# A change to a kernel

A Trainium2 kernel in raw Bass. Each change is traced through the code before it is run; then its result is given, and at the end why.

## The inputs

From the reference program:

~~~python
D_MODEL = 1024
BATCH = 1
SEQ = 256
DEPTH = 1
N_MOD = 6
EPS = 1e-6
GM_CHUNK = 128
GM_HEAD = 128
GM_GROUPS = D_MODEL // GM_HEAD
GM_WIDTH = GM_GROUPS * GM_HEAD
SSM_INNER = 2 * D_MODEL
SSM_HEAD_DIM = 64
SSM_HEADS = SSM_INNER // SSM_HEAD_DIM
SSM_GROUPS = 8
SSM_STATE = 128
SSM_CONV = 4
SSM_CHUNK = 128
CONV_DIM = SSM_INNER + 2 * SSM_GROUPS * SSM_STATE
D_FF = 4 * D_MODEL
IN_SIZES = (GM_WIDTH, GM_WIDTH, SSM_INNER, CONV_DIM, SSM_HEADS, D_MODEL, D_MODEL)
IN_WIDTH = sum(IN_SIZES)
DEPTH_2 = 2
N_MIXERS = 3
D_FF_2 = 2816
LN_EPS = 1e-5
DEEPNORM_ALPHA = (2 * DEPTH_2) ** 0.25
DEEPNORM_BETA = (8 * DEPTH_2) ** -0.25
A_HEADS = 8
A_HEAD_DIM = D_MODEL // A_HEADS
MOBA_BLOCK = 256
MOBA_TOPK = 3
MOBA_Q_CHUNK = 32
REL_BUCKETS = 32
REL_MAX_EXACT = REL_BUCKETS // 2
REL_MAX_DIST = 128
POOL_WINDOWS = (2, 4, 8, 16)
POOL_GROUP = D_MODEL // len(POOL_WINDOWS)
C_HEADS = 4
C_HEAD_DIM = D_MODEL // C_HEADS
C_CONV = 4
C_CHUNK = 64
_drawn_inputs = setup_inputs
def setup_inputs(seed=0):
    out = dict(first_inputs(seed))
    for name, value in second_inputs(seed + 1).items():
        if name != "x":
            out[name + "_2"] = value
    return out
def setup_inputs(seed=0):
    import zlib
    import numpy as np
    out = dict(_drawn_inputs(seed))
    spreads = {}
    factors = {'b_mod': 3.4,
     'gm_norm_w': 22.004,
     'gm_bs': 4.761,
     'conv_b': 8.0,
     'd_skip': 6.682,
     'ssm_norm_w': 6.571,
     'rel_bias_2': 4.799}
    for name, (base, spread) in spreads.items():
        noise = np.random.default_rng([zlib.crc32(name.encode()), seed]).standard_normal(out[name].shape)
        drawn = base * np.exp(spread * noise) if base else spread * noise
        out[name] = jnp.asarray(drawn.astype(out[name].dtype))
    for name, factor in factors.items():
        out[name] = (out[name] * factor).astype(out[name].dtype)
    return out
~~~

## The kernel

This version passes the check below. Parts that the changes do not touch are left out, as marked.

~~~python
import concourse.bass as bass
from concourse import mybir
from contextlib import ExitStack
F32 = mybir.dt.float32
F32R = mybir.dt.float32r
ACT = mybir.ActivationFunctionType
ALU = mybir.AluOpType
AX = mybir.AxisListType
P = 128
T = 256
TT = T // P
D = 1024
# ... lines 13 to 27 left out
SSM_GROUPS = 8
CONV = 4
WINDOWS = (2, 4, 8, 16)
MASKED = -1e30
# ... lines 32 to 47 left out
def with_mod(panels):
    rows = []
    for n, panel in enumerate(panels):
# ... lines 51 to 79 left out
INDEX = {s[0]: n for n, s in enumerate(STAGES)}
# ... lines 81 to 96 left out
AT = {panel: n for n, panel in enumerate(DENSE)}
MOD_ORDER = [j for name, j, p in PLAN if name == "mod" and p == 0]
def previous_groups():
    holder, before_it = {}, {}
    for stage, g, p in DENSE:
        if p == 0:
            for h, bank in enumerate(PLAN_BANKS[stage, g]):
                before_it[stage, g, h] = holder.get(bank)
            for h, bank in enumerate(PLAN_BANKS[stage, g]):
# ... lines 106 to 115 left out
PAIRS = 2 * SSM_GROUPS
# ... lines 117 to 129 left out
def two_blocks(nc, panels, x_in, c_in, cols_in, heads_in, ws_in, bs_in, wdt_in, rel_in, onehot_in, inv_in,
               skew, out):
    ctx = ExitStack()
    with ctx:
        def sb(name, shape, dt=F32, stack=ctx):
            return stack.enter_context(nc.sbuf_tensor(name, shape, dt))
# ... lines 136 to 143 left out
        ident_r = sb("ident_r", [P, P], F32R)
        never = sb("never", [P, P], F32R)
# ... lines 146 to 151 left out
        phase = ExitStack()
        H = sb("H", [P, KD, 2, T], F32R, phase)
# ... lines 154 to 156 left out
        z_t = sb("z_t", [P, 16, T], F32, phase)
        gate_a = sb("gate_a", [P, KD, T], F32, phase)
# ... lines 159 to 163 left out
        gate_b = sb("gate_b", [P, KD, T], F32, phase)
# ... lines 165 to 171 left out
        MX = sb("MX", [P, KD, 2, T], F32R, phase)
# ... lines 173 to 178 left out
        onehot = sb("onehot", [33, BIAS_COLS], F32, early)
        wdt = sb("wdt", [P, KD, 32], F32, early)
        sb("over_xbc1", [P, 4 * T - KD - HEADS - BIAS_COLS - 32 * KD], F32, early)
        mod_row = sb("mod_row", [P, 4 * CHUNK], F32, early)
        sb("over_xbc4", [P, 4, T], F32, early)
        ws = sb("ws", [P, KD, P], F32, early)
        sb("over_xbc6", [P, 4, T], F32, early)
        bs = sb("bs", [33, KD * P], F32, early)
        early.close()
        xbc = sb("xbc", [P, 32, T], F32, phase)
        tri = sb("tri", [P, P], F32, phase)
        heads = sb("heads", [P, 2, 32], F32, phase)
        c_r = sb("c_r", [P, KD, COPY], F32, phase)
        cb = sb("cb", [P, 2, 3 * P], F32, phase)
        wdt_r = sb("wdt_r", [P, KD, 2, 32], F32R, phase)
        dtv = sb("dtv", [P, 5, TT, 32], F32, phase)
# ... lines 195 to 200 stand in the diff
        yb_stack.close()
        second = ExitStack()
        sb("H_again", [P, KD, 2, T], F32, second)
        near = sb("near", [P, HEADS, T], F32, second)
        mlp = ExitStack()
        HH = sb("HH", [P, 32, 2, T], F32R, mlp)
        mlp.close()
        attn = ExitStack()
        qk = sb("qk", [P, 16, T], F32, attn)
        AO = sb("AO", [P, KD, 2, T], F32R, attn)
        v_tok = sb("v_tok", [P, TT, D], F32, attn)
        probs = sb("probs", [P, 4, 3 * P], F32, attn)
        probs_t = sb("probs_t", [P, 4, 3 * P], F32, attn)
        sm = sb("sm", [P, HEADS, 8], F32, attn)
        attn.close()
        pooling = ExitStack()
# ... lines 217 to 226 left out
        banks = ctx.enter_context(nc.psum_tensor("banks", [P, 2 * BANKS, CHUNK], F32))
        def sem(name):
            return ctx.enter_context(nc.semaphore(name))
        loaded = [sem(f"panel_loaded_{r}") for r in range(RAW)]
        panel_hi, panel_lo, half_used = sem("panel_hi"), sem("panel_lo"), sem("half_used")
        taken, activated = sem("banks_taken"), sem("activated")
        operand_hi, operand_lo = sem("operand_hi"), sem("operand_lo")
        first_bank_done = sem("first_bank_done")
        half_taken = {name: sem(f"{name}_taken") for name in GROUP_ORDER}
        bank_done, bank_x = sem("bank_done"), sem("bank_x")
        act_step = sem("act_step")
        vec_step = sem("vec_step")
        S = {n: sem(n) for n in (
            "x_loaded params_loaded c_loaded late_loaded consts_ready c_silu c_zero "
            "v_folded x_folded rel_hi rel_split v_log mod_used mod_summed mod_rowed mod_turned mod_taken ws_loaded dt_got silu_done mix_sum "
            "norm_whole stat_log mean_sum x_early squares stat_sums stat_var stat_root stat_mean norm_part norm_centred norm_y norm_hi norm_lo norm_x "
# ... lines 243 to 249 stand in the diff
            "pt_done pt_copied o_done o_hi o_lo "
            "pool_hi pool_lo pool_f pads_clear pool_block pool_kept pool_y_hi pool_y_lo inv_loaded x_stored").split()}
        block = ctx.enter_context(nc.Block())
        xb = XS[:, :, 0, :]
        sq = XS[:, :, 1, :]
        ev8 = ev[:, :, :, :].rearrange("p a b t -> p (a b) t")
        def mod_bank(j):
            k = MOD_ORDER.index(j)
            return MOD_AT[k % 2 if k < 4 else 0]
        def decay(n):
            flat = ev[:, :, :, :].rearrange("p a b t -> p (a b t)")
            return flat[:, n % 2 * 6 * P:(n % 2 + 1) * 6 * P]
        def mod_rows(j):
            k = MOD_ORDER.index(j)
            if k == len(MOD_ORDER) - 1:
                return part[:, :, :].rearrange("p a t -> p (a t)")
# ... lines 266 to 357 left out
        def _(sp):
# ... lines 359 to 383 left out
            for g in range(4):
                sp.wait_ge(S["norm_x"], KD * 5 + 2 * (g + 1))
                two = slice(2 * g, 2 * g + 2)
                sp.dma_start(out[:, two, :], xb[:, two, :]).then_inc(S["x_stored"], 16)
            sp.wait_ge(S["x_stored"], 64)
        @block.gpsimd
        def _(pool):
# ... lines 391 to 395 left out
            pool.memset(tri[:, :], 1.0).then_inc(S["consts_ready"], 1)
# ... lines 397 to 399 left out
            pool.affine_select(out=tri[:, :], in_=tri[:, :], compare_op=ALU.is_ge, fill=0.0,
                               base=0, pattern=[[1, P]], channel_multiplier=-1).then_inc(S["consts_ready"], 1)
            pool.wait_ge(S["consts_ready"], 7)
            pool.memset(rel[32:33, :], MASKED).then_inc(S["rel_masked"], 1)
# ... lines 404 to 418 left out
            pool.tensor_copy(bs_r[:, :], bs[:, :]).then_inc(S["bs_rounded"], 1)
            pool.wait_ge(S["bs_rounded"], 2)
            pool.tensor_tensor(bs_r[32:33, :], bs[32:33, :], bs_r[32:33, :], ALU.subtract).then_inc(S["bs_split"], 1)
            pool.wait_ge(S["bs_split"], 1)
            pool.wait_ge(S["squares"], 2 * KD)
            pool.tensor_tensor(sq[:, 0:4, :], sq[:, 0:4, :], sq[:, 4:8, :], ALU.add).then_inc(S["v_folded"], 1)
            pool.wait_ge(S["v_folded"], 1)
            pool.tensor_tensor(sq[:, 0:2, :], sq[:, 0:2, :], sq[:, 2:4, :], ALU.add).then_inc(S["v_folded"], 1)
            def gating(m):
                pool.wait_ge(S["y_skip"], m + 1)
                pool.tensor_tensor(xbc[:, m, :], xbc[:, m, :], z_t[:, m, :], ALU.mult).then_inc(S["y_gated"], 1)
            def y_lo(g):
                two = slice(2 * g, 2 * g + 2)
                pool.wait_ge(S["y_hi"], g + 1)
                pool.tensor_tensor(YB[:, two, 1, :], xbc[:, two, :], YB[:, two, 0, :], ALU.subtract)\
                    .then_inc(S["y_lo"], 1)
            for n in range(PAIRS):
                if n >= 2:
                    gating(n - 2)
# ... lines 438 to 445 stand in the diff
            gating(PAIRS - 1)
            for g in range(4, SSM_GROUPS):
                y_lo(g)
            pool.wait_ge(half_used, 2 * FIRST_PANEL[INDEX["out"]])
            row = HEADS * BIAS_COLS - 1
            skewed = skew.rearrange("q n -> (q n)")[P - 1:P - 1 + P * row].rearrange("(q n) -> q n", n=row)
            for h in range(HEADS):
                pool.dma_start(near[:, h, :], skewed[:, h * BIAS_COLS:h * BIAS_COLS + T]).then_inc(S["near_loaded"], 16)
            def add_first_group(n):
                k = n - 2
                done = BANKS * SUMMED_AHEAD.index(NORMED[k])
                pool.wait_ge(taken, FIRST_GROUP[INDEX[NORMED[k]]] + 1)
                pool.wait_ge(S["squares"], KD * n + BANKS)
                pool.wait_ge(S["stat_sums"], n)
                total = part[:, :, :]
                for b in range(1, 5):
# ... lines 462 to 465 left out
                    pool.tensor_tensor(total, XS[:, 0, :, :] if b == 1 else total, XS[:, b, :, :], ALU.add)\
# ... lines 467 to 470 left out
            for i in range(6):
# ... lines 472 to 479 left out
                for m in range(KD if i < 5 else 0):
                    at = COLS["ln_b"] + KD * i + m
                    pool.tensor_scalar(xb[:, m, :], xb[:, m, :], cols[:, at:at + 1], None, ALU.add)\
                        .then_inc(S["norm_x"], 1)
        @block.tensor
        def _(pe):
# ... lines 486 to 566 left out
            def plan_half(q, half, operand, ready=None):
# ... lines 568 to 570 left out
                for h, bank in enumerate(PLAN_BANKS[stage, g]):
# ... lines 572 to 641 left out
            def keep_busy(n, bank):
                for _ in range(n):
                    pe.matmul(banks[:, bank, 0:T], ident_r[:, :], never[:, :].unsqueeze(1).to_broadcast([P, 2, P]),
# ... lines 645 to 656 left out
            def bias_rows(first, n):
                for h in range(first, first + n):
# ... lines 659 to 661 left out
                    pe.matmul(to, rel_r[:, 0, h:h + 1].to_broadcast([33, P]), onehot_r[:, :], start=True, stop=False)
                    pe.matmul(to, rel_r[:, 1, h:h + 1].to_broadcast([33, P]), onehot_r[:, :], start=False, stop=True)\
# ... lines 664 to 703 left out
            def v_mixed(j):
# ... lines 705 to 710 left out
                pe.matmul(whole, ones_r[:, :], biases.unsqueeze(2).to_broadcast([33, 2, TT, P]), start=True, stop=False)
# ... lines 712 to 716 left out
            def running_sums():
                a_v = dtv[:, 3, :, :]
                pe.wait_ge(S["dt_a"], 1)
                pe.wait_ge(S["sgu_y"], 4)
                pe.matmul(banks[:, 5, 0:32], tri[:, :], a_v[:, 0, :], start=True, stop=True)
                pe.matmul(banks[:, 5, 32:64], ones[:, :], a_v[:, 0, :], start=True, stop=False)
                pe.matmul(banks[:, 5, 32:64], tri[:, :], a_v[:, 1, :], start=False, stop=True)
                for rows in (slice(0, 32), slice(32, 64)):
                    pe.matmul(banks[rows, 6, 0:P], a_v[:, 0, :], tri[:, :], start=True, stop=True)
                    second = banks[rows, 6, P:3 * P].rearrange("q (a i) -> q a i", a=2)
                    pe.matmul(second, a_v[:, 0, :], ones[:, :].unsqueeze(1).to_broadcast([P, 2, P]), start=True, stop=False)
                    last = pe.matmul(second, a_v[:, 1, :], tri[:, :].unsqueeze(1).to_broadcast([P, 2, P]),
# ... lines 729 to 771 left out
            B = xbc[:, 16:24, :]
            C = xbc[:, 24:32, :]
            def scores_and_tokens(g):
                if g:
                    pe.wait_ge(S["cb_copied"], g)
                if g >= 2:
                    pe.wait_ge(S["y_var"], g - 1)
                pe.matmul(banks[:, 3, 0:T], B[:, g, 0:P], C[:, g, :], start=True, stop=True)
                pe.matmul(banks[:, 3, T:3 * P], B[:, g, P:T], C[:, g, P:T], start=True, stop=True)\
                    .then_inc(S["cb_done"], 1)
                if g:
                    pe.wait_ge(S["xdt_done"], 2 * g)
                for t in range(TT):
                    for m in range(2):
                        last = pe.transpose(banks[:, 4, (2 * t + m) * P:(2 * t + m + 1) * P],
                                            xbc[:, 2 * g + m, t * P:t * P + P], ident[:, :])
                last.then_inc(S["xt_done"], 1)
            def decay_rows(n):
                for r in range(2):
                    if n:
# ... lines 792 to 801 stand in the diff
                pe.wait_ge(S["m_done"], n + 1)
                pe.wait_ge(S["xdt_done"], 2 * (g + 1))
                if n:
                    pe.wait_ge(S["y_skip"], n)
                m_of = decay(n)
                for r in range(2):
                    to = banks[HP * r:HP * r + HP, 7, 0:T]
                    cut = slice((n % 2 * 2 + r) * HP, (n % 2 * 2 + r + 1) * HP)
                    pe.matmul(to, xdt(g, 0)[:, cut], m_of[:, r * 3 * P:r * 3 * P + T], start=True, stop=False)
                    last = pe.matmul(to[:, P:T], xdt(g, 1)[:, cut], m_of[:, r * 3 * P + T:(r + 1) * 3 * P],
                                     start=False, stop=True)
                last.then_inc(S["y_done"], 1)
            def group_sums(g):
                pe.wait_ge(S["y_sq"], 2 * (g + 1))
                if g:
                    pe.wait_ge(S["y_var"], g)
                for m in range(2):
# ... lines 819 to 824 left out
            pe.wait_ge(S["never_set"], 1)
            pe.wait_ge(S["pick_set"], 1)
            pe.wait_ge(S["mod_taken"], 12)
            pe.wait_ge(S["silu_done"], SSM_GROUPS - 1)
            for n in range(PAIRS):
                if n == 8:
                    pe.wait_ge(S["silu_done"], SSM_GROUPS)
# ... lines 832 to 836 left out
                if n % 2 and n >= 3:
                    pe.wait_ge(S["cb_copied"], n // 2 + 1)
# ... lines 839 to 842 left out
            for q in range(AT["branch_ssm", 0, 0], len(DENSE)):
# ... lines 844 to 847 left out
                if q == AT["branch_ssm", 0, 0]:
                    group_sums(SSM_GROUPS - 1)
# ... lines 850 to 970 left out
        def _(act):
            def split(q, r, sl, turn, behind=None, halves=(0, 1)):
                for half in halves:
# ... lines 974 to 977 left out
                    act.activation(w_hi[:, sl, w], raw[:, r, w], ACT.Copy).then_inc(panel_hi, 1)
# ... lines 979 to 992 left out
            def round_into(dest, blocks=BANKS):
                view = dest[:, :, 0, :].rearrange("p (g b) t -> p g b t", b=blocks)
                def post(s, g, G):
                    act.wait_ge(taken, FIRST_GROUP[s] + g + 1)
                    act.activation(view[:, g, :, :], ev[:, G, 0:blocks, :], ACT.Copy).then_inc(operand_hi, 1)
# ... lines 998 to 1026 left out
            def border_root(n, mean, stage_name):
# ... lines 1028 to 1035 left out
                act.activation(st[:, 2, :], st[:, 1, :], ACT.Exp, scale=-0.5).then_inc(S["stat_root"], 1)
            def norm_rounded(k, src, bias, stage_name):
                for m in range(KD):
                    act.wait_ge(S["norm_y"], KD * k + m + 1)
                    if bias is None:
                        ins = act.activation(H[:, m, 0, :], src[:, m, :], ACT.Copy)
                    else:
                        ins = act.activation(H[:, m, 0, :], src[:, m, :], ACT.Identity, bias=bias[:, m:m + 1])
# ... lines 1044 to 1050 left out
            for h in range(0, HEADS, 2):
                act.wait_ge(S["rev_done"], h + 1)
                act.activation(rev[:, h, :], banks[:, 1, :], ACT.Copy).then_inc(S["rev_copied"], 1)
# ... lines 1054 to 1060 left out
            act.activation(ident_r[:, :], ident[:, :], ACT.Copy).then_inc(S["ident_r_ready"], 1)
            act.wait_ge(S["late_loaded"], 32)
            act.activation(wdt_r[:, :, 0, :], wdt[:, :, :], ACT.Copy).then_inc(S["wdt_hi"], 1)
            def split_half(q, half):
                split(q, *raw_place(q), halves=(half,))
            def x_rounded(blocks):
                for m in blocks:
                    act.wait_ge(S["norm_y"], m + 1)
                    act.activation(H[:, m, 0, :], ev8[:, m, :], ACT.Identity, bias=mod[:, m:m + 1])\
# ... lines 1070 to 1091 left out
            def first_taps(g, h):
                n = GROUP_ORDER["xbc"].index(g)
                need(act, S["silu_done"], n - 1)
                bank_ready("xbc", g, h)
                for b in (2 * h, 2 * h + 1):
                    m = BANKS * g + b
                    w, c0 = COLS["conv_w"] + CONV * m + CONV - 1, COLS["conv_b"] + m
                    act.activation(ev[:, n % 2, b, :], banks[:, PLAN_BANKS["xbc", g][h], b % 2 * T:b % 2 * T + T],
                                   ACT.Identity, bias=cols[:, c0:c0 + 1], scale=cols[:, w:w + 1])\
                        .then_inc(S["conv_first"], 1)
            def conv_silu(n):
# ... lines 1103 to 1106 left out
                act.activation(by_group(xbc[:, :, :])[:, g, :, :], ev[:, n % 2, :, :], ACT.Silu).then_inc(S["silu_done"], 1)
            def copy_turned(j):
                act.wait_ge(S["sgu_vt"], j + 1)
                act.activation(v_nat[:, 2 * j:2 * j + 2, :, :].rearrange("p m t d -> p (m t d)"),
                               banks[:, 5 + j % 3, :], ACT.Copy).then_inc(S["sgu_vcopy"], 1)
            def sgu_rounded(j):
                act.wait_ge(S["sgu_y"], j + 1)
                act.activation(YA[:, 2 * j:2 * j + 2, 0, :], u_t[:, 2 * j:2 * j + 2, :], ACT.Copy).then_inc(S["sgu_hi"], 1)
            def logs_and_roots():
                act.preload_act_table_set("natural_log_exp_and_others")
                act.activation(ea[:, :], heads[:, 1, :], ACT.Exp).then_inc(S["dt_ea"], 1)
                act.wait_ge(S["dt_y"], 1)
                act.activation(dtv[:, 0, :, :], dtv[:, 0, :, :], ACT.Exp).then_inc(S["dt_exp"], 1)
# ... lines 1120 to 1122 left out
                act.activation(st[:, 2, :], st[:, 1, :], ACT.Exp, scale=-0.5).then_inc(S["stat_root"], 1)
            def dt_log():
                act.wait_ge(S["dt_one"], 1)
                act.activation(dtv[:, 0, :, :], dtv[:, 0, :, :], ACT.Ln).then_inc(S["dt_ln"], 1)
            owed = None
            for q in range(AT["u", 0, 0], FILL):
# ... lines 1129 to 1136 left out
                if after == ("z", 2, 1):
                    act.wait_ge(S["cum_done"], 1)
                    act.activation(cum_r[:, :], banks[0:64, 6, 0:3 * P], ACT.Copy).then_inc(S["cum_hi"], 1)
# ... lines 1140 to 1149 left out
                if owed is not None:
                    conv_silu(owed)
                    owed = None
                if ends and name == "v":
                    v_squares(g, 0)
                    v_squares(g, 1)
                if ends and name == "xbc":
                    owed = GROUP_ORDER["xbc"].index(g)
                if after == ("u", 1, 1):
                    logs_and_roots()
                if after == ("z", 0, 0):
                    dt_log()
                if after == ("z", 1, 0):
                    sgu_rounded(0)
                    sgu_rounded(1)
                if after == ("z", 1, 1):
# ... lines 1166 to 1176 stand in the diff
                    act.wait_ge(S["y_done"], n - 1)
                for r in range(2):
                    h = 2 * n + r
                    for t, (at, size) in enumerate(((0, T), (T, P))):
                        act.activation(decay(n)[:, 3 * P * r + at:3 * P * r + at + size],
                                       banks[:, 5 + r, at:at + size], ACT.Exp,
                                       bias=dtv[:, 4, t, h:h + 1]).then_inc(S["exp_done"], 1)
            def y_square(m):
                act.wait_ge(S["y_gated"], m + 1)
                if m >= 4:
                    act.wait_ge(S["y_sums"], m // 2 - 1)
                act.activation(sq[:, m % 4, :], xbc[:, m, :], ACT.Square).then_inc(S["y_sq"], 1)
            def y_roots(first, count):
                act.wait_ge(S["y_var"], first + count)
                at = first % 4
                if first == 0:
                    act.preload_act_table_set("natural_log_exp_and_others")
                act.activation(st[:, at:at + count, :], st[:, at:at + count, :], ACT.Ln).then_inc(S["y_log"], count)
                act.wait_ge(S["y_log"], first + count)
                act.activation(st[:, at:at + count, :], st[:, at:at + count, :], ACT.Exp, scale=-0.5)\
                    .then_inc(S["y_root"], count)
            def y_hi(g):
                act.wait_ge(S["y_f"], 2 * (g + 1))
                act.activation(YB[:, 2 * g:2 * g + 2, 0, :], xbc[:, 2 * g:2 * g + 2, :], ACT.Copy).then_inc(S["y_hi"], 1)
            act.wait_ge(S["sgu_lo"], 4)
# ... lines 1202 to 1209 stand in the diff
                    split_half(q + SPLIT, half)
                    name, g, p = DENSE[q]
                    if p == 1 and half == 1 and name in ("gate_a", "gate_b"):
                        for h in range(2):
                            evict(gate_a if name == "gate_a" else gate_b, ACT.Tanh, name, g, h, 0.5)
                if n == 10:
                    y_roots(0, 4)
                if n == 12:
                    act.wait_ge(half_used, 2 * AT["gate_b", 1, 1] + 2)
                if n >= 12:
                    y_hi(n - 12)
            y_square(PAIRS - 2)
            y_roots(4, 2)
            y_roots(6, 1)
            y_square(PAIRS - 1)
            for q in range(AT["branch_ssm", 0, 0], len(DENSE)):
# ... lines 1226 to 1229 left out
                for half in range(2):
                    if p == 3:
                        view = MX[:, BANKS * g + 2 * half:BANKS * g + 2 * half + 2, 0, :]
                        act.wait_ge(S["mix_sum"], 2 * g + half + 1)
                        act.activation(view, ev8[:, BANKS * g + 2 * half:BANKS * g + 2 * half + 2, :], ACT.Copy, scale=0.5)\
# ... lines 1235 to 1247 left out
            def layer_norm(stage_name, last=False):
# ... lines 1249 to 1252 left out
                else:
                    for m in range(KD):
                        act.wait_ge(S["norm_y"], KD * norms[0] + m + 1)
                        act.activation(xb[:, m, :], xb[:, m, :], ACT.Identity, bias=cols[:, at + m:at + m + 1])\
# ... lines 1257 to 1265 left out
            def exps(h):
                act.wait_ge(S["s_max"], h + 1)
                pr = probs[:, h % 4, :]
                act.activation(pr[:, 0:P], pr[:, 0:P], ACT.Exp, bias=sm[:, h, 2:3], accum_out=sm[:, h, 4:5])\
                    .then_inc(S["p_exp"], 1)
                act.activation(pr[:, P:3 * P], pr[:, P:3 * P], ACT.Exp, bias=sm[:, h, 3:4], accum_out=sm[:, h, 5:6])\
                    .then_inc(S["p_exp"], 1)
            def probs_turned(h):
# ... lines 1274 to 1276 left out
                act.activation(probs_t[:, h % 4, :], banks[:, NEAR + 2, 0:3 * P], ACT.Copy).then_inc(S["pt_copied"], 1)
            def head_rounded(h):
                act.wait_ge(S["o_done"], h + 1)
                act.activation(AO[:, h, 0, :], banks[:, head_bank(h), 0:T], ACT.Copy).then_inc(S["o_hi"], 1)
            for i in range(14):
# ... lines 1282 to 1285 left out
                if i in (3, 7):
                    for t in range(TT):
                        act.activation(v_tok[:, t, i // 4 * CHUNK:i // 4 * CHUNK + CHUNK], banks[:, value_bank(i // 4, t), :],
                                       ACT.Copy).then_inc(S["v_copied"], 1)
# ... lines 1290 to 1306 left out
            def pool_kept():
                s = INDEX["pool_in"]
                products_done(s, 0)
                act.activation(pu[:, BANKS:KD, PAD:], group_banks(FIRST_GROUP[s] % 2), ACT.Copy).then_inc(taken, 1)
            def pool_pair_kept(w):
# ... lines 1312 to 1317 left out
                act.activation(pu[:, 2 * w:2 * w + 2, PAD:], banks[:, bank:bank + 2, 0:T], ACT.Copy)\
                    .then_inc(S["pool_kept"] if w else taken, 1)
            def pool_rounded(n):
                b = (slice(BANKS, KD), slice(2, 4), slice(0, 2))[n]
                act.wait_ge(S["pool_f"], n + 1)
                act.activation(PG[:, b, 0, :], pooled[:, b, :], ACT.Copy).then_inc(S["pool_hi"], 1)
            def pool_scaled(n):
                act.wait_ge(half_used, 2 * POOLED + n + 1)
                for b in range(BANKS):
                    at = COLS["pool_scale"] + BANKS * (1 - n) + b
                    act.activation(H[:, BANKS * n + b, 0, :], banks[:, pool_bank(n, b), 0:T], ACT.Copy,
# ... lines 1329 to 1349 left out
        def _(vec):
# ... lines 1351 to 1394 left out
            def glu_post(s, g, G):
                vec.wait_ge(activated, before("activated", s) + g + 1)
                vec.scalar_tensor_tensor(ev[:, G, 0:2, :], ev[:, G, 0:2, :], 0.5,
                                         banks[:, BANKS * G + 2:BANKS * G + BANKS, 0:T], ALU.mult, ALU.mult)\
                    .then_inc(taken, 1)
                lo_into(HH[:, 0:22, :, :], 2)(s, g, G)
            def relu2_post(s, g, G):
                vec.wait_ge(activated, before("activated", s) + g + 1)
                vec.tensor_tensor(ev[:, G, :, :], group_banks(G), ev[:, G, :, :], ALU.mult).then_inc(taken, 1)
                lo_into(HH[:, :, :, :])(s, g, G)
            def deep_x(m, e):
                return vec.scalar_tensor_tensor(xb[:, m, :], xb[:, m, :], ALPHA, e, ALU.mult, ALU.add)
            def gated_x(col):
                def new_x(m, e):
                    return vec.scalar_tensor_tensor(xb[:, m, :], e, mod[:, col + m:col + m + 1], xb[:, m, :],
                                                    ALU.mult, ALU.add)
                return new_x
            def add_block(name, m):
# ... lines 1413 to 1416 left out
                ins = vec.tensor_tensor(part[:, :, :], XS[:, 0, :, :] if m == 1 else part[:, :, :], XS[:, m, :, :], ALU.add)
# ... lines 1418 to 1457 left out
            def variance(n, mean, eps, stage=None):
# ... lines 1459 to 1463 left out
                if mean:
                    step(vec.scalar_tensor_tensor(st[:, 1, :], banks[:, b + 1, 0:T], eps, st[:, 3, :], ALU.add, ALU.subtract))
                    vec.tensor_scalar(st[:, 1, :], st[:, 1, :], eps, None, ALU.max).then_inc(S["stat_var"], 1)
                elif stage in NORMED:
                    vec.tensor_scalar(st[:, 1, :], banks[:, b + 1, 0:T], eps, None, ALU.add).then_inc(S["stat_var"], 1)
                else:
                    vec.tensor_scalar(st[:, 1, :], banks[:, b, T:2 * T], eps, None, ALU.add).then_inc(S["stat_var"], 1)
# ... lines 1471 to 1473 left out
            def apply_norm(k, dest, scale, bias, stage_name, mean=False, operand=True):
                def scaled(m):
                    if mean:
                        vec.wait_ge(S["norm_centred"], KD * (k - 3) + m + 1)
                    vec.scalar_tensor_tensor(dest[:, m, :], xb[:, m, :], scale[:, m:m + 1], st[:, 2, :], ALU.mult,
                                             ALU.mult).then_inc(S["norm_y"], 1)
                def lo(m):
                    vec.wait_ge(S["norm_hi"], KD * k + m + 1)
                    if bias is None:
                        ins = vec.tensor_tensor(H[:, m, 1, :], dest[:, m, :], H[:, m, 0, :], ALU.subtract)
                    else:
                        ins = vec.scalar_tensor_tensor(H[:, m, 1, :], dest[:, m, :], bias[:, m:m + 1], H[:, m, 0, :],
                                                       ALU.add, ALU.subtract)
# ... lines 1487 to 1505 left out
            def mod_sums(j, p):
# ... lines 1507 to 1511 left out
                for c in range(4):
                    weights, by = raw[:, q % RAW, c * CHUNK:c * CHUNK + CHUNK], c_r[:, 4 * p + c, 0:1]
                    if c == 0 and p == 0:
                        step(vec.tensor_scalar(to, weights, by, None, ALU.mult))
                    elif c < 3:
                        step(vec.scalar_tensor_tensor(to, weights, by, to, ALU.mult, ALU.add))
                    else:
                        vec.scalar_tensor_tensor(to, weights, by, to, ALU.mult, ALU.add).then_inc(S["mod_summed"], 1)
                vec.wait_ge(S["mod_summed"], 2 * (k - ROWS) + p + 1)
            def mod_column(j):
                at = 4 * j
                to, bias = mod[:, at:at + 4], cols[:, COLS["b_mod"] + at:COLS["b_mod"] + at + 4]
                vec.wait_ge(S["mod_turned"], MOD_ORDER.index(j) + 1)
                if j in (2, 3, 8, 9):
                    ins = vec.scalar_tensor_tensor(to, banks[:, mod_bank(j), 0:4], 1.0, bias, ALU.add, ALU.add)
                else:
                    ins = vec.tensor_tensor(to, banks[:, mod_bank(j), 0:4], bias, ALU.add)
                ins.then_inc(S["mod_taken"], 1)
            def x_normed(blocks):
                for m in list(blocks) + [None]:
                    if m is not None:
                        vec.scalar_tensor_tensor(ev8[:, m, :], xb[:, m, :], mod[:, KD + m:KD + m + 1], st[:, 2, :], ALU.mult,
                                                 ALU.mult).then_inc(S["norm_y"], 1)
                    if m != blocks[0]:
                        b = blocks[-1] if m is None else m - 1
                        vec.wait_ge(S["norm_hi"], b + 1)
                        vec.scalar_tensor_tensor(H[:, b, 1, :], ev8[:, b, :], mod[:, b:b + 1], H[:, b, 0, :], ALU.add,
# ... lines 1539 to 1548 left out
                vec.tensor_copy(rev[:, h, :], banks[:, 2, :]).then_inc(S["rev_other"], 1)
            vec.wait_ge(S["squares"], KD)
            step(vec.tensor_tensor(sq[:, 0:4, :], sq[:, 0:4, :], sq[:, 4:8, :], ALU.add))
            vec.tensor_tensor(sq[:, 0:2, :], sq[:, 0:2, :], sq[:, 2:4, :], ALU.add).then_inc(S["x_folded"], 1)
            vec.wait_ge(S["params_loaded"], 16)
            mod_rowed(2)
            variance(0, False, EPS, "x")
            inverse_root(0)
            mod_rowed(0)
            mod_column(2)
            split_half(0, 0)
            mod_column(0)
            vec.wait_ge(S["mod_taken"], 2)
            x_normed(range(2))
            split_half(0, 1)
            x_normed(range(2, BANKS))
            split_half(1, 0)
# ... lines 1566 to 1571 stand in the diff
            split_half(2, 0)
            split_half(2, 1)
            mod_rowed(3)
            mod_sums(1, 0)
            mod_sums(1, 1)
            mod_column(3)
            split_half(3, 0)
            mod_column(1)
            vec.wait_ge(S["mod_taken"], 4)
            x_normed(range(BANKS, BANKS + 2))
            split_half(3, 1)
            x_normed(range(BANKS + 2, KD))
            scratch, y_v, dt_v, a_v, ncum = (dtv[:, n, :, :] for n in range(5))
            def dt_argument():
                vec.wait_ge(S["dt_raw"], 1)
                raw_dt = banks[:, 7, 0:P].rearrange("p (t a h) -> p t a h", t=TT, a=2)
                step(vec.tensor_copy(scratch, raw_dt[:, :, 1, :]))
                step(vec.tensor_tensor(y_v, raw_dt[:, :, 0, :], scratch, ALU.add))
                step(vec.tensor_tensor(y_v, y_v, heads[:, 0, :].unsqueeze(1).to_broadcast([P, TT, 32]), ALU.add))
                vec.scalar_tensor_tensor(scratch, y_v, -1.0, y_v, ALU.mult, ALU.min).then_inc(S["dt_y"], 1)
                vec.wait_ge(S["dt_y"], 1)
                vec.engine_nop().then_inc(S["dt_got"], 1)
            def dt_plus_one():
                vec.wait_ge(S["dt_exp"], 1)
                vec.tensor_scalar(scratch, scratch, 1.0, None, ALU.add).then_inc(S["dt_one"], 1)
            def dt_and_a():
                vec.wait_ge(S["dt_ln"], 1)
                step(vec.scalar_tensor_tensor(dt_v, y_v, 0.0, scratch, ALU.max, ALU.add))
                vec.wait_ge(S["dt_ea"], 1)
                vec.scalar_tensor_tensor(a_v, dt_v, -1.0, ea[:, :].unsqueeze(1).to_broadcast([P, TT, 32]),
                                         ALU.mult, ALU.mult).then_inc(S["dt_a"], 1)
            def running_sums():
                vec.wait_ge(S["cum_done"], 1)
                vec.tensor_scalar(ncum, banks[:, 5, 0:64].rearrange("p (t h) -> p t h", t=TT), -1.0, None, ALU.mult)\
                    .then_inc(S["cum_got"], 1)
                vec.wait_ge(S["cum_hi"], 1)
                vec.tensor_tensor(cum_r[32:64, :], banks[32:64, 6, 0:3 * P], cum_r[32:64, :], ALU.subtract)\
                    .then_inc(S["cum_lo"], 1)
            def v_normed():
                vec.wait_ge(S["stat_root"], 2)
                for m in range(KD):
                    at = COLS["gm_norm"] + m
                    vec.scalar_tensor_tensor(v_t[:, m, :], v_t[:, m, :], cols[:, at:at + 1], st[:, 2, :], ALU.mult,
                                             ALU.mult).then_inc(S["sgu_vn"], 1)
            def sgu_gated(j):
                two = slice(2 * j, 2 * j + 2)
                vec.wait_ge(S["sgu_mix"], j + 1)
                mixed = banks[:, (6, 7, 5, 6)[j], :].rearrange("p (m t) -> p m t", m=2)
                vec.tensor_tensor(u_t[:, two, :], mixed, u_t[:, two, :], ALU.mult).then_inc(S["sgu_y"], 1)
            def sgu_rest(j):
                two = slice(2 * j, 2 * j + 2)
                vec.wait_ge(S["sgu_hi"], j + 1)
                vec.tensor_tensor(YA[:, two, 1, :], u_t[:, two, :], YA[:, two, 0, :], ALU.subtract).then_inc(S["sgu_lo"], 1)
            def other_taps(g, h):
                n = GROUP_ORDER["xbc"].index(g)
                bank = PLAN_BANKS["xbc", g][h]
                for tap in range(CONV - 2, -1, -1):
# ... lines 1629 to 1633 left out
                    for b in (2 * h, 2 * h + 1):
                        w = COLS["conv_w"] + CONV * (BANKS * g + b) + tap
                        last = vec.scalar_tensor_tensor(ev[:, n % 2, b, back:T], banks[:, bank, b % 2 * T:b % 2 * T + T - back],
                                                        cols[:, w:w + 1], ev[:, n % 2, b, back:T], ALU.mult, ALU.add)
                    last.then_inc(S["conv_tap"] if tap else half_taken["xbc"], 1)
            turned = 4
            for q in range(AT["u", 0, 0], FILL):
# ... lines 1641 to 1658 left out
                if after == ("u", 0, 1):
                    dt_argument()
                if after == ("u", 1, 0):
                    variance(1, False, EPS, "v")
                if after == ("z", 0, 0):
                    v_normed()
                if after == ("z", 0, 1):
                    dt_and_a()
                if after == ("z", 1, 1):
                    sgu_rest(0)
                    sgu_rest(1)
                if after == ("xbc", 6, 0):
                    sgu_rest(2)
                    sgu_rest(3)
                if after == ("z", 2, 1):
                    running_sums()
# ... lines 1675 to 1680 stand in the diff
                    vec.wait_ge(S["y_done"], 2 * (g - 1))
                for t in range(TT):
                    vec.tensor_tensor(xdt(g, t).rearrange("p (h d) -> p h d", h=4),
                                      banks[:, 4, t * T:t * T + T].rearrange("p (h d) -> p h d", h=4),
                                      dtv[:, 2, t, 4 * g:4 * g + 4].unsqueeze(2).to_broadcast([P, 4, HP]),
                                      ALU.mult).then_inc(S["xdt_done"], 1)
            def skip(m):
                at = COLS["d_skip"] + m
                vec.wait_ge(S["y_done"], m + 1)
                vec.scalar_tensor_tensor(xbc[:, m, :], xbc[:, m, :], cols[:, at:at + 1], banks[:, 7, 0:T],
                                         ALU.mult, ALU.add).then_inc(S["y_skip"], 1)
            def y_variance(g):
                vec.wait_ge(S["y_sums"], g + 1)
                if g >= 4:
                    vec.wait_ge(S["y_f"], 2 * (g - 3))
                vec.tensor_scalar(st[:, g % 4, :], banks[:, 3, 0:T], EPS, None, ALU.add).then_inc(S["y_var"], 1)
            def y_normed(g):
                vec.wait_ge(S["y_root"], g + 1)
                for m in (2 * g, 2 * g + 1):
                    at = COLS["ssm_norm"] + m
                    vec.scalar_tensor_tensor(xbc[:, m, :], xbc[:, m, :], cols[:, at:at + 1], st[:, g % 4, :],
                                             ALU.mult, ALU.mult).then_inc(S["y_f"], 1)
            def half_banks(stage, g, h):
                return banks[:, PLAN_BANKS[stage, g][h], :].rearrange("p (b t) -> p b t", t=T)
            def bank_ready(stage, g, h, panels):
                if h == 0:
                    vec.wait_ge(first_bank_done, DENSE_ORDER.index((stage, g)) + 1)
                else:
                    vec.wait_ge(half_used, 2 * AT[stage, g, panels - 1] + 2)
            def gate_times(g, h):
                two = slice(BANKS * g + 2 * h, BANKS * g + 2 * h + 2)
                vec.wait_ge(half_taken["gate_a"], taken_count("gate_a", g, h))
                bank_ready("branch_gm", g, h, 2)
                vec.scalar_tensor_tensor(gate_a[:, two, :], gate_a[:, two, :], 1.0, half_banks("branch_gm", g, h),
                                         ALU.add, ALU.mult).then_inc(half_taken["branch_gm"], 1)
            def mixed(g, h):
                two = slice(BANKS * g + 2 * h, BANKS * g + 2 * h + 2)
                vec.wait_ge(half_taken["gate_b"], taken_count("gate_b", g, h))
                bank_ready("branch_ssm", g, h, 4)
                vec.scalar_tensor_tensor(ev8[:, two, :], gate_b[:, two, :], 1.0, half_banks("branch_ssm", g, h),
                                         ALU.add, ALU.mult).then_inc(half_taken["branch_ssm"], 1)
                vec.wait_ge(half_taken["branch_ssm"], 2 * g + h + 1)
                vec.tensor_tensor(ev8[:, two, :], ev8[:, two, :], gate_a[:, two, :], ALU.add).then_inc(S["mix_sum"], 1)
            def mixed_rest(g, h):
                two = slice(BANKS * g + 2 * h, BANKS * g + 2 * h + 2)
                vec.wait_ge(operand_hi, 2 * g + h + 1)
                vec.scalar_tensor_tensor(MX[:, two, 1, :], ev8[:, two, :], 0.5, MX[:, two, 0, :], ALU.mult, ALU.subtract)\
                    .then_inc(operand_lo, 1)
            for n in range(PAIRS):
                if n >= 4 and n % 2 == 0:
                    y_variance((n - 4) // 2)
# ... lines 1732 to 1737 stand in the diff
                    skip(n - 1)
                for q, half in fill_halves(n):
                    split_half(q + SPLIT, half)
                    name, g, p = DENSE[q]
                    if p == 1 and half == 1 and name == "branch_gm":
                        for h in range(2):
                            gate_times(g, h)
                if 11 <= n < 15:
                    y_normed(n - 11)
            skip(PAIRS - 1)
            for q in range(AT["branch_ssm", 0, 0], len(DENSE)):
                name, g, p = DENSE[q]
                n = q - AT["branch_ssm", 0, 0]
                if n == 1:
                    y_variance(7)
                for half in range(2):
                    if p == 3:
                        mixed(g, half)
                    else:
                        split_half(q + SPLIT, half)
                if n < 4:
                    y_normed(4 + n)
                if p == 3:
                    for half in range(2):
                        split_half(q + SPLIT, half)
                        mixed_rest(g, half)
# ... lines 1764 to 1785 left out
            def biased_scores(h):
# ... lines 1787 to 1790 left out
                vec.scalar_tensor_tensor(pr[:, 0:P], b[:, 0:P], SCALE, near[:, h, P:T], ALU.mult, ALU.add)\
                    .then_inc(S["s_biased"], 1)
                vec.scalar_tensor_tensor(pr[:, P:3 * P], b[:, P:3 * P], SCALE, near[:, h, :], ALU.mult, ALU.add)\
# ... lines 1794 to 1798 left out
                vec.tensor_scalar(sm[:, h, 2:4], sm[:, h, 0:2], -1.0, None, ALU.mult).then_inc(S["s_max"], 1)
            def normed_probs(h):
# ... lines 1801 to 1803 left out
                vec.tensor_scalar(pr[:, 0:P], pr[:, 0:P], sm[:, h, 6:7], None, ALU.mult)
                vec.tensor_scalar(pr[:, P:3 * P], pr[:, P:3 * P], sm[:, h, 7:8], None, ALU.mult).then_inc(S["p_norm"], 1)
# ... lines 1806 to 1831 left out
            def doubled(w, first, last):
# ... lines 1833 to 1838 left out
                step(vec.tensor_tensor(here[:, :, PAD:], there[:, :, PAD:], there[:, :, PAD - reach:PAD + T - reach], ALU.add))
            def pool_means(*pairs):
                edge = max(WINDOWS)
                vec.wait_ge(S["inv_loaded"], 16)
                for w in pairs:
                    b, sums = slice(2 * w, 2 * w + 2), pw[:, LEVEL[w]:LEVEL[w] + 2, PAD:]
                    mark(vec.tensor_tensor(pooled[:, b, 0:edge], sums[:, :, 0:edge],
                                           inv[:, w, :].unsqueeze(1).to_broadcast([P, 2, edge]), ALU.mult))
                    step(vec.scalar_tensor_tensor(pooled[:, b, edge:T], sums[:, :, edge:T], 1.0 / WINDOWS[w],
                                                  pu[:, b, PAD + edge:], ALU.mult, ALU.subtract))
# ... lines 1849 to 1855 left out
            def pool_scaled(n):
                for b in range(BANKS):
                    at = COLS["pool_scale"] + BANKS * (1 - n) + b
                    vec.wait_ge(S["pool_y_hi"], BANKS * n + b + 1)
                    vec.scalar_tensor_tensor(H[:, BANKS * n + b, 1, :], banks[:, pool_bank(n, b), 0:T], cols[:, at:at + 1],
                                             H[:, BANKS * n + b, 0, :], ALU.mult, ALU.subtract)\
# ... lines 1862 to 1961 left out
~~~

## The check

Each version is built for the chip and then run in the instruction-level simulator with its race detector on. The run must end, and the outputs must be finite and agree with the reference within bounds. A version can fail by a data race, a semaphore race, a deadlock, NaN or inf, wrong values, a read of memory that it has not written, or a refusal by the build. The simulator fills memory that was never written with NaN and refuses most reads of bytes that still belong to an earlier tile.

## Change 1, to the kernel above

~~~diff
--- before.py
+++ after.py
@@ -195,6 +195,7 @@
         ea = sb("ea", [P, 32], F32, phase)
         cum_r = sb("cum_r", [64, 3 * P], F32R, phase)
         pick_r = sb("pick_r", [64, 32], F32R, phase)
+        causal = sb("causal", [P, 3, P], F32, phase)
         phase.close()
         yb_stack = ExitStack()
         YB = sb("YB", [P, 16, 2, T], F32R, yb_stack)
@@ -243,7 +244,7 @@
             "ident_r_ready "
             "sgu_vn sgu_vt sgu_vcopy sgu_mix sgu_y sgu_hi sgu_lo ws_masked "
             "wdt_hi wdt_lo dt_raw dt_y dt_exp dt_one dt_ln dt_ea dt_a pick_set bs_clear bs_rounded bs_split y_log cum_done cum_got cum_hi cum_lo "
-            "cb_done cb_copied xt_done xdt_done row_done exp_done never_set m_done y_done y_skip "
+            "cb_done cb_copied causal_set xt_done xdt_done row_done exp_done never_set m_done y_done y_skip "
             "y_gated y_sq y_sums y_var y_root y_f y_hi y_lo "
             "rel_loaded rel_masked rev_done rev_copied rev_other rev_stored near_loaded "
             "conv_first conv_tap tiny_set v_copied s_done s_biased s_max p_exp p_norm "
@@ -438,8 +439,8 @@
                 pool.wait_ge(S["exp_done"], 4 * (n + 1))
                 pool.wait_ge(S["cb_copied"], n // 2 + 1)
                 two = decay(n).rearrange("p (r i) -> p r i", r=2)
-                pool.tensor_tensor(two, two, cb[:, n // 2 % 2, :].unsqueeze(1).to_broadcast([P, 2, 3 * P]),
-                                   ALU.mult).then_inc(S["m_done"], 1)
+                pool.scalar_tensor_tensor(two, two, -MASKED, cb[:, n // 2 % 2, :].unsqueeze(1).to_broadcast([P, 2, 3 * P]),
+                                          ALU.min, ALU.mult).then_inc(S["m_done"], 1)
                 if n >= 12:
                     y_lo(n - 12)
             gating(PAIRS - 2)
@@ -792,10 +793,7 @@
                         pe.wait_ge(S["exp_done"], 4 * (n - 1) + 2 * (r + 1))
                     h = 2 * n + r
                     pick = pick_r[:, h:h + 1].to_broadcast([64, P])
-                    pe.matmul(banks[:, 5 + r, 0:3 * P], pick, cum_r[:, :], start=True, stop=False)
-                    diagonal = banks[:, 5 + r, :].rearrange("p (a i) -> p a i", i=P)[:, 0:3:2, :]
-                    last = pe.matmul(diagonal, ident_r[:, :], never[:, :].unsqueeze(1).to_broadcast([P, 2, P]),
-                                     start=False, stop=True)
+                    last = pe.matmul(banks[:, 5 + r, 0:3 * P], pick, cum_r[:, :], start=True, stop=True)
                 last.then_inc(S["row_done"], 1)
             def head_outputs(n):
                 g = n // 2
@@ -1166,11 +1164,6 @@
                     sgu_rounded(2)
                     sgu_rounded(3)
             conv_silu(owed)
-            def cb_copy(g):
-                act.wait_ge(S["cb_done"], g + 1)
-                if g >= 2:
-                    act.wait_ge(S["m_done"], 2 * (g - 1))
-                act.activation(cb[:, g % 2, :], banks[:, 3, 0:3 * P], ACT.Copy).then_inc(S["cb_copied"], 1)
             def decays(n):
                 act.wait_ge(S["row_done"], n + 1)
                 if n >= 2:
@@ -1202,8 +1195,6 @@
             act.wait_ge(S["cum_got"], 1)
             for n in range(PAIRS):
                 decays(n)
-                if n % 2 == 0:
-                    cb_copy(n // 2)
                 if n >= 2:
                     y_square(n - 2)
                 for q, half in fill_halves(n):
@@ -1566,6 +1557,8 @@
             split_half(1, 1)
             vec.wait_ge(S["consts_ready"], 7)
             vec.tensor_scalar(never[:, :], tri[:, :], -1.0, -MASKED, ALU.add, ALU.mult).then_inc(S["never_set"], 1)
+            vec.memset(causal[:, 1, :], 1.0)
+            vec.tensor_copy(causal[:, 0:3:2, :], tri[:, :].unsqueeze(1).to_broadcast([P, 2, P])).then_inc(S["causal_set"], 1)
             vec.tensor_tensor(pick_r[:, :], ident[0:64, 0:32], ident[0:64, 32:64], ALU.add).then_inc(S["pick_set"], 1)
             vec.wait_ge(S["wdt_hi"], 1)
             vec.tensor_tensor(wdt_r[:, :, 1, :], wdt[:, :, :], wdt_r[:, :, 0, :], ALU.subtract).then_inc(S["wdt_lo"], 1)
@@ -1675,6 +1668,14 @@
                 behind = PLAN[PLAN.index(DENSE[q + SPLIT]) + 1]
                 if behind[0] == "mod":
                     mod_sums(*behind[1:])
+            def scores_masked(g):
+                vec.wait_ge(S["cb_done"], g + 1)
+                if g == 0:
+                    vec.wait_ge(S["causal_set"], 1)
+                if g >= 2:
+                    vec.wait_ge(S["m_done"], 2 * (g - 1))
+                vec.tensor_tensor(cb[:, g % 2, :], banks[:, 3, 0:3 * P], causal[:, :, :].rearrange("p a i -> p (a i)"),
+                                  ALU.mult).then_inc(S["cb_copied"], 1)
             def tokens_times_dt(g):
                 vec.wait_ge(S["xt_done"], g + 1)
                 if g >= 2:
@@ -1732,6 +1733,7 @@
                 if n >= 2:
                     skip(n - 2)
                 if n % 2 == 0:
+                    scores_masked(n // 2)
                     tokens_times_dt(n // 2)
                 if n == PAIRS - 1:
                     y_variance(6)
~~~

### Trace

1. Hunks in diff order.
 - Line 195: new SBUF tile `causal` [P, 3, P] F32, 1536 bytes per partition, last on the `phase` stack.
 - Line 243: new semaphore `causal_set`.
 - Line 438: Pool's product into `decay(n)` becomes `scalar_tensor_tensor` with min 1e30, then mult by `cb`; it still increments `m_done`.
 - Line 792: the `never` matmul into banks 5 and 6 is removed; the `pick` matmul becomes start=True, stop=True.
 - Lines 1166 and 1202: ScalarE's `cb_copy` and its call are removed.
 - Line 1566: VectorE fills `causal`.
 - Lines 1675 and 1732: VectorE gains `scores_masked(g)`, which reads bank 3, writes `cb` and increments `cb_copied`.

2. Placement of `causal`. It follows `pick_r` on the stack, so no earlier `phase` tile moves. It is written before `xbc`, while the `early` tiles live. From `onehot` on, `early` holds 4T-KD-HEADS words up to `mod_row` (1008), then 2048, 1024, 1024, 1024 and 1024 words: 7152. `xbc` takes 32*256 = 8192 words. The few `early` lines left out would need over 1040 words to pass `xbc`, and the filler's `- KD - HEADS` points to 16 of their words. `causal`, above `xbc`, is then likely clear of them. Growth is 1.5 KiB; the total cannot be formed from the printed lines.

3. Who writes `causal` before its first read? `vec.memset(causal[:, 1, :], 1.0)` fills block 1, and `vec.tensor_copy(causal[:, 0:3:2, :], tri...)` fills blocks 0 and 2, so all 384 columns are written. Both stand after `vec.wait_ge(S["consts_ready"], 7)`, the wait that already guarded the read of `tri` for `never`. The memset has no increment; the copy behind it on the same queue carries `causal_set`. The Trainium skill's PSUM page describes VectorE's queue as strict FIFO, and its VectorE page says the next op does not start until the pipe empties, while warning that a same-engine read needs a semaphore. The first reader waits `causal_set` >= 1, from a later completion on that FIFO. The blocks do not overlap. Closed.

4. Are the masked positions the right ones? `tri` keeps 1 where i - p >= 0. Bank 3 receives `B[:, g, 0:P]` against all 256 columns of C, so its partition is the source token and its column the target. Columns 0:128 are a diagonal block, 128:256 are wholly allowed, and 256:384 are the diagonal for tile 1. `causal` is tri, ones, tri. The old `never` was zero where tri is 1 and -1e30 where tri is 0, on blocks 0 and 2 through `[:, 0:3:2, :]`. The sets agree.

5. Can the unmasked exponent produce NaN? The bank holds the target's running sum, and the bias is minus the source's. With `a_v` negative, a forbidden target earlier than its source gives a positive exponent, so Exp may reach +inf. Pool then computes min(value, 1e30), which is finite, before multiplying by `cb`, whose forbidden entries are score times 0. 1e30 * 0 = 0. Allowed exponents are at most about zero, so min leaves them unchanged. The order `ALU.min, ALU.mult` is what prevents inf * 0. An intermediate inf in `ev` is possible, but `head_outputs` reads it only after `m_done`. The output sees zeros, as with the additive mask.

6. Does the removed matmul leave a partial group? `pick` by `cum_r` writes all of 0:3P with start=True, the exact range that the two Exp reads cover (0:T and T:3P). `last` is now this matmul, and after r = 1 it carries `row_done`. `never` and `ident_r` stay for `keep_busy`. Closed.

7. Reuse of `cb`. g = 0 writes slot 0, g = 1 slot 1, g = 2 slot 0 again. Pool read slot 0 for n = 0 and 1. `vec.wait_ge(S["m_done"], 2 * (g - 1))` is 2 at g = 2, met after n = 1. At g = 7 it is 12, after n = 11, the last reader of group 5. Pool reads behind `cb_copied` >= n//2 + 1: 1 at n = 0, 4 at n = 7, 8 at n = 15. VectorE makes eight increments, replacing ScalarE's eight. No other increment of `cb_copied` is printed.

8. Bank 3. `scores_and_tokens(g)` waits `cb_copied` >= g before overwriting scores, and `y_var` >= g - 1 before overwriting a variance. Group sums at odd n >= 3 stand behind `cb_copied` >= n//2 + 1. VectorE reads only after `cb_done` >= g + 1, whose increment is on the second score matmul. PE's next work is bank 4, and its later writes to bank 3 stand behind its `cb_copied` waits, so the PSUM page's rule against two engines in one bank is kept. ScalarE no longer reads bank 3 in the pair loop.

9. Does VectorE's new place close a cycle? At even n it runs the variance, `skip(n - 2)`, `scores_masked(n//2)` and then `tokens_times_dt(n//2)`. The tokens call already waits `xt_done` g + 1, issued by PE after `cb_done`, and `y_done` 2(g - 1). `head_outputs(2g - 3)` gives that `y_done` only after `m_done` >= 2g - 2. So the two new waits are implied by the waits that tokens already has next. PE reaches group g + 1 only with `xdt_done` 2(g + 1), which comes after the new increment.
   First trip: VectorE n = 0 waits `cb_done` 1, needing no earlier Pool work; Pool n = 0 then gets `cb_copied` 1.
   Middle trip, n = 4: VectorE takes `y_variance(0)` before scores 2, and PE's scores 2 wait `y_var` 1.
   Last group: VectorE n = 14 waits `cb_done` 8 and `m_done` 12. Pool at n = 11 needs `cb_copied` 6 and gating(9), that is `skip(9)`, run on VectorE at n = 11. No wait points forward. PE's loop lines 832 to 836 are left out, but the waits they issue are unchanged.

10. Removed ScalarE waits. `cb_copy` waited on `cb_done` and `m_done`. `decays(n)` still waits `row_done` n + 1 and `y_done` n - 1 before reusing the `ev` half, and that `y_done` implies `m_done` n - 1. No printed ScalarE access leaned on the removed waits.

11. Operand legality. `scores_masked` has one PSUM input, one SBUF input and an SBUF output, all 384 columns; one PSUM tensor input is allowed. The causal copy is [P, 2, P] on both sides. Pool's operands `ev` and `cb` are SBUF, so PSUM is not touched, with shape [P, 2, 3P]. Is `scalar_tensor_tensor` an instruction that Pool takes? Every printed use in the old kernel is on `vec`. The Trainium skill does not say either way for GpSimd, and no printed line closes this.

12. Weighing. Mask layout, overflow clamp, slot reuse, bank order and wait graph all close. The riskiest new access is VectorE's write of `cb[:, g % 2, :]` against Pool's earlier read, closed by the `m_done` wait of 2(g - 1). What stays open is the build's acceptance of Pool's fused instruction. The forecast is a pass, with a build refusal as the main alternative.

Verdict before the run: it passes the check (chance of passing: 60 in 100).

### Result

The version was refused by the build.

~~~text
ValueError: I-318: Engine Pool is invalid for TensorScalarPtr instruction. Must be DVE. A scalar_tensor_tensor runs only on the Vector engine (DVE), and the compiler refuses the program. Use nc.vector.scalar_tensor_tensor
  line 1961, in kernel: two_blocks(nc, *args)
  line 390, in two_blocks: @block.gpsimd
  line 442, in _: pool.scalar_tensor_tensor(two, two, -MASKED, cb[:, n // 2 % 2, :].unsqueeze(1).to_broadcast([P, 2, 3 * P]),
~~~

## Trying a fix

The build names line 442, `pool.scalar_tensor_tensor(two, two, -MASKED, ...)`, and refuses it because engine Pool is invalid for TensorScalarPtr, which must be DVE. Lines 390 and 1961 are its callers. Step 11 left this acceptance open. The change set it off by turning Pool's `tensor_tensor` into the fused min and mult. The cap must stay: a forbidden Exp can be inf, and inf times the zeroed `cb` entry is NaN. The repair needs min before mult in forms Pool takes, with a completion wait between the dependent instructions. The kernel already has Pool `tensor_scalar` and `tensor_tensor`. Splitting on Pool leaves VectorE's order unchanged and `m_done` at one increment per pair. No other printed Pool line uses the fused form.

~~~diff
--- before.py
+++ after.py
@@ -245,5 +245,5 @@
             "sgu_vn sgu_vt sgu_vcopy sgu_mix sgu_y sgu_hi sgu_lo ws_masked "
             "wdt_hi wdt_lo dt_raw dt_y dt_exp dt_one dt_ln dt_ea dt_a pick_set bs_clear bs_rounded bs_split y_log cum_done cum_got cum_hi cum_lo "
-            "cb_done cb_copied causal_set xt_done xdt_done row_done exp_done never_set m_done y_done y_skip "
+            "cb_done cb_copied causal_set xt_done xdt_done row_done exp_done never_set m_capped m_done y_done y_skip "
             "y_gated y_sq y_sums y_var y_root y_f y_hi y_lo "
             "rel_loaded rel_masked rev_done rev_copied rev_other rev_stored near_loaded "
@@ -440,6 +440,8 @@
                 pool.wait_ge(S["cb_copied"], n // 2 + 1)
                 two = decay(n).rearrange("p (r i) -> p r i", r=2)
-                pool.scalar_tensor_tensor(two, two, -MASKED, cb[:, n // 2 % 2, :].unsqueeze(1).to_broadcast([P, 2, 3 * P]),
-                                          ALU.min, ALU.mult).then_inc(S["m_done"], 1)
+                pool.tensor_scalar(two, two, -MASKED, None, ALU.min).then_inc(S["m_capped"], 1)
+                pool.wait_ge(S["m_capped"], n + 1)
+                pool.tensor_tensor(two, two, cb[:, n // 2 % 2, :].unsqueeze(1).to_broadcast([P, 2, 3 * P]),
+                                   ALU.mult).then_inc(S["m_done"], 1)
                 if n >= 12:
                     y_lo(n - 12)
~~~

Both Pool instructions have forms already present in the kernel. `m_capped` reaches n + 1 exactly when pair n is capped, so the product reads finished values, and `m_done` still counts once per pair. The wait depends only on the Pool instruction before it, so it closes no cycle. One more semaphore is used. The main remaining risk is a fault the refusal hid, in the space for `causal`, its later reuse, or an objection to the intermediate inf. Chance of passing: 82 in 100.

The patched version produced NaN or inf.

~~~text
NonfiniteError: dt.float32@banks_set+2560:[[4096, 128], [1, 256]]_acted has 31 nonfinite elements, 0.0946044921875%
~~~

### A second try, on top of the first

The Pool refusal is gone and a fault that it hid now shows: the first patch left the Exp unbounded and capped it afterwards. The message names a value computed from `banks` at offset 2560, 128 rows by 256. With `CHUNK` 512 columns in a bank, as T per pair of blocks implies, 2560 is bank 5: the first activation of `decays` for r = 0. 31 of 32768 values is 0.0946 percent. Removing the `never` matmul leaves a forbidden target's sum minus a later source's sum positive, so Exp overflows, and the check rejects the inf before Pool's min. The exponent must be bounded before Exp. Relu of source sum minus target sum, then Exp with scale -1, keeps allowed entries and gives 1 elsewhere, which `cb` zeroes. Pool's cap is then needless.

~~~diff
--- before.py
+++ after.py
@@ -245,5 +245,5 @@
             "sgu_vn sgu_vt sgu_vcopy sgu_mix sgu_y sgu_hi sgu_lo ws_masked "
             "wdt_hi wdt_lo dt_raw dt_y dt_exp dt_one dt_ln dt_ea dt_a pick_set bs_clear bs_rounded bs_split y_log cum_done cum_got cum_hi cum_lo "
-            "cb_done cb_copied causal_set xt_done xdt_done row_done exp_done never_set m_capped m_done y_done y_skip "
+            "cb_done cb_copied causal_set xt_done xdt_done row_done decay_gap exp_done never_set m_done y_done y_skip "
             "y_gated y_sq y_sums y_var y_root y_f y_hi y_lo "
             "rel_loaded rel_masked rev_done rev_copied rev_other rev_stored near_loaded "
@@ -440,6 +440,4 @@
                 pool.wait_ge(S["cb_copied"], n // 2 + 1)
                 two = decay(n).rearrange("p (r i) -> p r i", r=2)
-                pool.tensor_scalar(two, two, -MASKED, None, ALU.min).then_inc(S["m_capped"], 1)
-                pool.wait_ge(S["m_capped"], n + 1)
                 pool.tensor_tensor(two, two, cb[:, n // 2 % 2, :].unsqueeze(1).to_broadcast([P, 2, 3 * P]),
                                    ALU.mult).then_inc(S["m_done"], 1)
@@ -1174,7 +1172,9 @@
                     h = 2 * n + r
                     for t, (at, size) in enumerate(((0, T), (T, P))):
-                        act.activation(decay(n)[:, 3 * P * r + at:3 * P * r + at + size],
-                                       banks[:, 5 + r, at:at + size], ACT.Exp,
-                                       bias=dtv[:, 4, t, h:h + 1]).then_inc(S["exp_done"], 1)
+                        to = decay(n)[:, 3 * P * r + at:3 * P * r + at + size]
+                        act.activation(to, banks[:, 5 + r, at:at + size], ACT.Relu,
+                                       bias=dtv[:, 4, t, h:h + 1], scale=-1.0).then_inc(S["decay_gap"], 1)
+                        act.wait_ge(S["decay_gap"], 4 * n + 2 * r + t + 1)
+                        act.activation(to, to, ACT.Exp, scale=-1.0).then_inc(S["exp_done"], 1)
             def y_square(m):
                 act.wait_ge(S["y_gated"], m + 1)
@@ -1577,5 +1577,5 @@
             split_half(3, 1)
             x_normed(range(BANKS + 2, KD))
-            scratch, y_v, dt_v, a_v, ncum = (dtv[:, n, :, :] for n in range(5))
+            scratch, y_v, dt_v, a_v, cum = (dtv[:, n, :, :] for n in range(5))
             def dt_argument():
                 vec.wait_ge(S["dt_raw"], 1)
@@ -1598,5 +1598,5 @@
             def running_sums():
                 vec.wait_ge(S["cum_done"], 1)
-                vec.tensor_scalar(ncum, banks[:, 5, 0:64].rearrange("p (t h) -> p t h", t=TT), -1.0, None, ALU.mult)\
+                vec.tensor_scalar(cum, banks[:, 5, 0:64].rearrange("p (t h) -> p t h", t=TT), 1.0, None, ALU.mult)\
                     .then_inc(S["cum_got"], 1)
                 vec.wait_ge(S["cum_hi"], 1)
~~~

Relu leaves no negative distance, so Exp of its negation lies between 0 and 1 and no inf arises. Forbidden entries meet a zero in `cb`. Each Exp waits for its own `decay_gap` count, four per pair, and `exp_done` keeps its counts, so the bank release still follows the last bank read. No tile is added. The risks are a left-out reader of the negated sums, which would see the sign change, and a later fault still hidden, such as the reuse of `causal`. Chance of passing: 84 in 100.

The patched version passed the check.

The run confirms that the refusal is gone and that Relu before Exp keeps every value finite; no run tested a hunk alone, nor ran it on a chip. The patch cures the fault. It gives up Pool's cap, and each Exp now waits for its own Relu. Try 1's "The cap must stay" is false: with the exponent bounded before Exp, no cap is needed. Both tries allow for left-out lines: the first for what the refusal hid, the second for a reader of the negated sums.

## Why change 1 failed

The rule comes from the message: a fused `scalar_tensor_tensor` is taken on the Vector engine only. Before the change Pool issued a plain `tensor_tensor` here, which the build accepts. The second rule is the check's: a nonfinite result of a ScalarE activation is refused where it arises, even if a later instruction would bound it. The `never` matmul protected those lines by adding -1e30 to forbidden exponents before Exp.

On a chip. The build refuses this version, so no program exists and nothing reaches a chip.

The trace in hindsight. Step 11 reached the deciding question, "Is `scalar_tensor_tensor` an instruction that Pool takes?", noted that every printed use in the old kernel is on `vec`, and left it open. Step 12 then forecast a pass. The printed code gave a strong hint: Pool's printed compute calls are `memset`, `affine_select`, `tensor_copy`, `tensor_tensor` and `tensor_scalar`, while more than twenty `scalar_tensor_tensor` calls all stand on `vec`. A first use of an instruction on an engine deserved the larger weight.

Step 5 foresaw an inf in `ev` and held it harmless because `head_outputs` reads only after `m_done`. The first try kept that assumption, and its run showed that the check refuses the inf itself. The arithmetic of the min was not at fault; its place after Exp was. For the inf, the second try answers the check: in the first try the min would have bounded it before the product with `cb`.

Step 3 also leans on the queue's order to let `causal_set` cover the memset, though the VectorE page warns that the drain is not a data-visibility fence; the patched version keeps those two lines, and its pass shows only that the check accepts them. Step 2's 7152 words sum only the printed tiles, and its clearance rests on an inference about the tiles left out. Step 4's mask layout stands in the patched version, whose outputs agreed with the reference.

To carry over. When a change gives Pool an instruction that the kernel issued only on the Vector engine, check that the builder takes it there: `scalar_tensor_tensor` is refused on Pool, though `tensor_tensor` and `tensor_scalar` stand there in the kernel. When a change drops a mask added before Exp, bound the exponent before Exp: a clamp behind it comes too late for a check that refuses the inf.
